# A change to a kernel

A Trainium2 kernel in raw Bass. Each change is traced through the code before it is run; then its result is given, and at the end why.

## The inputs

From the reference program:

~~~python
D_MODEL = 2048
BATCH = 1
SEQ = 256
DEPTH = 2
W_CONV = D_MODEL // 2
HEAD_DIM = 64
N_Q_HEADS = (D_MODEL // 2) // HEAD_DIM
N_KV_HEADS = N_Q_HEADS // 4
GQA_GROUP = N_Q_HEADS // N_KV_HEADS
W_ATT = N_Q_HEADS * HEAD_DIM
W_KV = N_KV_HEADS * HEAD_DIM
W_MIX = W_CONV + W_ATT
IN_SPLITS = [W_CONV, W_CONV, W_CONV, W_ATT, W_KV, W_KV, W_ATT]
W_IN = sum(IN_SPLITS)
CONV_WIDTH = 31
CONV_PAD = CONV_WIDTH // 2
WINDOW = 128
BLK = 128
NUM_BUCKETS = 32
MAX_DISTANCE = 128
PLE_DIM = 256
EPS = 1e-6
NEG = -1e30
N_MIXERS = 2
BLOCK = 128
NEG_INF = -1e30
RMS_EPS = 1e-6
FOX_HEAD_DIM = 64
FOX_HEADS = D_MODEL // FOX_HEAD_DIM
FOX_WIDTH = FOX_HEADS * FOX_HEAD_DIM
FOX_IN = 4 * FOX_WIDTH + FOX_HEADS
SWA_HEAD_DIM = 64
SWA_Q_HEADS = D_MODEL // SWA_HEAD_DIM
SWA_KV_HEADS = SWA_Q_HEADS // 8
SWA_GROUP = SWA_Q_HEADS // SWA_KV_HEADS
SWA_WINDOW = 128
SWA_WIDTH = SWA_Q_HEADS * SWA_HEAD_DIM
SWA_KV_WIDTH = SWA_KV_HEADS * SWA_HEAD_DIM
ROPE_THETA = 500000.0
def setup_inputs(seed=0):
    out = dict(first_inputs(seed))
    for name, value in second_inputs(seed + 1).items():
        if name != "x":
            out[name + "_2"] = value
    return out
def setup_inputs(seed=0):
    import zlib
    import numpy as np
    out = dict(_drawn_inputs(seed))
    spreads = {}
    factors = {'norm_g': 5.873,
     'conv_b': 4.519,
     'cln_g': 7.49,
     'cln_b': 8.0,
     'sink': 8.0,
     'pe_g': 4.456,
     'norm_g_2': 6.484,
     'swa_sinks_2': 35.066,
     'final_g_2': 7.501}
    for name, (base, spread) in spreads.items():
        noise = np.random.default_rng([zlib.crc32(name.encode()), seed]).standard_normal(out[name].shape)
        drawn = base * np.exp(spread * noise) if base else spread * noise
        out[name] = __import__('jax').numpy.asarray(drawn.astype(out[name].dtype))
    for name, factor in factors.items():
        out[name] = (out[name] * factor).astype(out[name].dtype)
    return out
~~~

## The kernel

This version passes the check below. Parts that the changes do not touch are left out, as marked.

~~~python
from contextlib import ExitStack, contextmanager
import numpy as np
import concourse.bass as bass
from concourse import mybir
F32 = mybir.dt.float32
F32R = mybir.dt.float32r
ALU = mybir.AluOpType
ACT = mybir.ActivationFunctionType
AX = mybir.AxisListType
P = 128
S = 256
D = 2048
KT = D // P
# ... lines 14 to 17 left out
PK = 2
PIECES = KT // PK
# ... lines 20 to 22 left out
QSCALE = float(HD) ** -0.5
# ... lines 24 to 51 left out
class Tally:
# ... lines 53 to 57 left out
    def inc(self, name, by=1):
        self.n[name] = self.n.get(name, 0) + by
        self.latest = name
        return self.sems[name], by
# ... lines 62 to 64 left out
    def again(self, name, back=0):
        v = self.n.get(name, 0) - back
        if v < 1:
            raise ValueError(f"a wait for {v} {name}")
        for reg, per in self.loops:
            if per.get(name):
                v = reg * per[name] + v
        return self.sems[name], v
    def see(self, name, by=1):
        self.skip(name, by)
        return self.again(name)
# ... lines 76 to 80 left out
    def loop(self, eng, name, turns):
        before = dict(self.n)
# ... lines 83 to 98 left out
def two_blocks(nc, x, p, norm_g, w_in, conv_w, conv_b, cln_g, cln_b, sink, rel_bias, w_out, w_pe, pe_g,
# ... lines 100 to 103 left out
    with ExitStack() as ctx:
        def sb(name, shape, dt=F32):
            return ctx.enter_context(nc.sbuf_tensor(name, [P] + shape, dt))
        def bank(name, n=1):
# ... lines 108 to 136 left out
        gains = sb("gains", [8, KT])
# ... lines 138 to 165 left out
        SB, TB, OB, MB = (AA[:, i * CH:(i + 1) * CH] for i in range(4))
        ACC = {0: G[0], 1: G[1], "S": AA[:, 0:2 * CH], "O": AA[:, 2 * CH:4 * CH]}
        def x_bank(g, n):
            return ((G[1][:, (n // 2) * CH:(n // 2 + 1) * CH], (SB, TB)[n // 2])[g % 2])[:, (n % 2) * S:(n % 2 + 1) * S]
# ... lines 170 to 173 left out
        names = """w_rounded w_split w_used gemm_free operand_ready
# ... lines 175 to 181 left out
            x_rounded y_rounded p_rounded masked ln_centred conv_gated keys_roped waited""".split()
# ... lines 183 to 205 left out
        def _(sp):
# ... lines 207 to 222 left out
            def chunk(w, col, order=INORDER, before=None):
                for n, i in enumerate(order):
                    if before and n in before:
                        before[n]()
                    load(w(PK * i, PK * i + PK, col))
# ... lines 228 to 231 left out
                def go():
                    cols = slice(g * CH, (g + 1) * CH)
                    sp.dma_start(u[:, :].rearrange("p (b d) -> p b d", b=NB)[:, :, cols],
                                 x[0].rearrange("(b p) d -> p b d", p=P)[:, :, cols]).then_inc(*t.dma(f"x_in{g}"))
# ... lines 236 to 256 left out
            for l in range(depth):
# ... lines 258 to 273 left out
                for n, c in enumerate(ORDER):
                    before = None
                    if l == 0 and n == 0:
                        before = {g: x_part(g) for g in range(4)} | {4: consts}
                    if n == 4:
                        before = {0: bias0}
                    if n == 7:
                        before = {4: bias1}
                    if n < 4:
                        chunk(lambda a, b, n: vg[:, a:b, :, n, :], n, before=before)
                    else:
                        chunk(wi, c, before=before)
# ... lines 286 to 293 left out
            def fox_part(part, g):
                return lambda a, b, c: fin[:, a:b, bass.ds(g * CH + part * D, CH)] if not isinstance(g, int) \
                    else fin[:, a:b, g * CH + part * D:g * CH + part * D + CH]
            def fox_bias(g):
                sp.wait_ge(*t.again("ck_out"))
                sp.sem_inc(sems["waited"], 1)
                sp.wait_ge(*t.again("maxed"))
                sp.sem_inc(sems["waited"], 1)
                src = ck_d.rearrange("(g c) s -> g c s", c=GH)[g]
# ... lines 303 to 309 stand in the diff
            load(fin[:, :, 4 * D:4 * D + FH])
            chunk(fox_part(1, 0), 0)
            def next_group(g):
                chunk(fox_part(0, g), 0, before={5: lambda: fox_bias(g)})
                chunk(fox_part(1, g), 0)
# ... lines 315 to 338 left out
            with t.loop(sp, "swa", 3) as g:
                chunk(wg_d, g, before={7: lambda: swa_keys(g)})
# ... lines 341 to 372 left out
        def _(pe):
# ... lines 374 to 418 left out
            def chunk(kind, x_, parity, work=None, ready=False, order=INORDER, pieces=PIECES, begin=True, end=True, back=1, halves=False):
# ... lines 420 to 429 left out
                work = work or {}
                for n, i in enumerate(order[:pieces]):
                    if ready and n % 2 == 0:
                        pe.wait_ge(*t.see("operand_ready"))
                    gemm_piece(kind, ACC[parity], xh, xl, n, i, begin and n == 0, end and n == pieces - 1,
                               [work.get(2 * n, ()), work.get(2 * n + 1, ())], halves and n == pieces - 1)
            XY = ((a_hi, a_lo), (b_hi, b_lo))
# ... lines 437 to 439 left out
            def stats(sums=1):
# ... lines 441 to 451 left out
            def spread_rs(roots=(diag,)):
                def go():
                    pe.wait_ge(*t.see("rs_ready"))
                    pe.wait_ge(*t.again(misc_reader[0]))
                    for i, root in enumerate(roots):
                        mm = pe.matmul(MB[:, i * S:(i + 1) * S], ones[:, :], root[:, :, :].rearrange("p b s -> p (b s)"),
                                       start=i == 0, stop=True, skip_group_check=True)
                    mm.then_inc(*t.inc("rs_spread"))
                    t.skip("rs_taken")
                    misc_reader[0] = "rs_taken"
                return go
# ... lines 463 to 495 left out
            def attend(kind, i, values):
                def go():
# ... lines 498 to 504 left out
                    for kb in range(NB):
                        n = [x[0] for x in pairs].index(kb)
                        first = pairs[n][1]
# ... lines 508 to 517 left out
            def heads(kind, values, at=0, extra=()):
                work = {}
# ... lines 520 to 528 left out
            def turn_x(g):
                def go():
# ... lines 531 to 533 left out
                    for n in range(4):
                        dst = x_bank(g, n)
# ... lines 536 to 538 left out
                    mm.then_inc(*t.inc("x_turned"))
                    t.skip("h_new")
                return go
            def turn_gains():
                pe.wait_ge(*t.see("gains_in", 16))
                n = depth * KT
                pe.transpose(MB[:, 0:n], vec_rows[0:n, :], ident[0:n, :][:, 0:n]).then_inc(*t.inc("gains_turned"))
                t.skip("gains_done")
            def turn_consts():
                pe.wait_ge(*t.see("consts_in", 16 * CONSTS))
                pe.wait_ge(*t.again("gains_done"))
# ... lines 550 to 554 left out
                for c in range(CC):
                    mm = pe.transpose(OB[:, c * n:(c + 1) * n], conv_rows[:, c * P:(c + 1) * P], ident[0:n, :][:, 0:n])
                mm.then_inc(*t.inc("vec_turned"))
                t.skip("vec_done")
# ... lines 559 to 568 stand in the diff
                flip = l % 2
                def turn_p():
                    pe.wait_ge(*t.see("p_in", 16))
                    pe.wait_ge(*t.again(misc_reader[0]))
# ... lines 573 to 579 left out
                def ln_sum(n):
                    def go():
                        pe.wait_ge(*t.see("ln_sum"))
# ... lines 583 to 595 left out
                def ln_spread():
                    pe.wait_ge(*t.see("ln_pow"))
                    pe.matmul(SB[:, 0:S], ones[:, :], diag2[:, :, :].rearrange("p b s -> p (b s)"), start=True,
                                    stop=True).then_inc(*t.inc("ln_spread"))
# ... lines 600 to 602 left out
                    return lambda j: keys(j)[:, g * S:(g + 1) * S]
                def values1(g):
                    return lambda j, kb: v[:, kb, (2 * g + j // 4) * HD:(2 * g + j // 4 + 1) * HD]
                def keys_there():
# ... lines 607 to 614 stand in the diff
                chunk("T", A, p1)
                chunk("T", A, p0, work=score_slots("full", keys1(0), 3, 3, keys_there))
                chunk("T", A, p1, work=heads("full", values1(0), 5))
                chunk("T", A, p0, work=score_slots("full", keys1(1), 3, 3, taken))
                chunk("T", A, p1, work=heads("full", values1(1), 6))
                chunk("T", A, p0)
                pe.wait_ge(*t.again("p_split"))
                for c in range(4):
# ... lines 623 to 629 stand in the diff
                for c in range(4):
                    chunk("T", A, (p1, p0)[c % 2], ready=c == 0)
                t.skip("h_new", 4)
            A, B = XY if depth % 2 == 0 else XY[::-1]
            chunk("T", A, 0, ready=True, work={11: [stats(2)], 15: [spread_rs((diag, diag2))]})
# ... lines 635 to 638 left out
            for k in range(KT):
                for m, (w, xx) in enumerate(((w_hi, A[0]), (w_lo, A[0]), (w_hi, A[1]))):
# ... lines 641 to 715 left out
            work = heads("causal", swa_values, 6)
# ... lines 717 to 728 left out
        def _(dve):
            t = Tally(sems, PER)
            def split():
                if not t.loops and t.n["w_split"] >= RING + TOTAL:
                    return
                slot = t.n["w_split"] % RING
                dve.wait_ge(*t.see("w_rounded"))
                dve.tensor_tensor(w_lo[:, slot, :], stage[:, slot, :], w_hi[:, slot, :].bitcast(F32), ALU.subtract).then_inc(*t.inc("w_split"))
            def chunk(hooks=None, pieces=PIECES):
                for i in range(pieces):
                    split()
                    for step in (hooks or {}).get(i, ()):
                        step()
            def evac(parity, how, pieces=PIECES):
                def go():
                    dve.wait_ge(*t.see("gemm_done", pieces))
                    dve.wait_ge(*t.again("gemm_free"))
                    how(g4(parity))
                return go
            def scaled(dst, k=1.0):
                def how(g):
                    dve.wait_ge(*t.own())
                    dve.scalar_tensor_tensor(out=dst, in0=g, scalar=k, in1=spread(rs[:, 0:S], 0, CT),
                                                op0=ALU.mult, op1=ALU.mult).then_inc(*t.inc("gemm_free"))
                return how
            def keys_values():
                def how(g):
                    dve.wait_ge(*t.own())
                    dve.tensor_tensor(kk[:, 0, :].rearrange("p (j s) -> p j s", j=2), g[:, 0:2, :],
                                         spread(rs[:, 0:S], 0, 2), ALU.mult).then_inc(*t.inc("dve_step"))
                    for b in range(NB):
                        dve.tensor_scalar(v[:, b, 0:S], g[:, 2 + b, :], rs[:, S + b:S + b + 1], None, ALU.mult).then_inc(*t.inc("gemm_free" if b else "dve_step"))
                return how
            def var():
                def go():
                    dve.wait_ge(*t.see("stat_done"))
                    dve.wait_ge(*t.own())
                    dve.tensor_scalar(rs[:, S:], MB[:, 0:NB], 1.0 / D, EPS, ALU.mult, ALU.add).then_inc(*t.inc("var_ready"))
# ... lines 767 to 777 left out
                    dve.tensor_tensor(s_[:, 0:2, :], s_[:, 0:2, :], s_[:, 2:4, :], ALU.add).then_inc(*t.inc("dve_step"))
# ... lines 779 to 782 left out
                        dve.tensor_tensor(s_[:, 0, :], s_[:, 0, :], s_[:, 1, :], ALU.add).then_inc(*t.inc("dve_step"))
# ... lines 784 to 786 left out
            def low(dst, g, gain):
                def go():
                    for k in range(4 * g, 4 * g + 4):
                        dve.wait_ge(*t.see("x_rounded"))
                        dve.scalar_tensor_tensor(out=dst[1][:, k, :], in0=h[:, k, :], scalar=gain(k),
                                                 in1=dst[0][:, k, :].bitcast(F32), op0=ALU.mult,
                                                 op1=ALU.subtract).then_inc(*t.inc("operand_ready" if k % 4 == 3 else "dve_step"))
                return go
# ... lines 795 to 813 left out
            def with_sink(sink_ap):
                def go():
                    dve.wait_ge(*t.own())
                    s8 = spread(sink_ap, 1, NB)
                    dve.tensor_tensor(top[:, :, :], mx[:, :, :], s8, ALU.max).then_inc(*t.inc("dve_step"))
                    dve.wait_ge(*t.own())
                    dve.tensor_scalar(nbias[:, :, :], top[:, :, :], -1.0, None, ALU.mult).then_inc(*t.inc("dve_step"))
                    dve.tensor_tensor(es[:, :, :], s8, top[:, :, :], ALU.subtract).then_inc(*t.inc("maxed"))
# ... lines 822 to 824 left out
            def norms(kind, lot):
                def go():
# ... lines 827 to 829 left out
                        dve.tensor_tensor(d, d, es[:, 4 * lot:4 * lot + 4, :], ALU.add).then_inc(*t.inc("dve_step"))
# ... lines 831 to 833 left out
                    for j in range(4 * lot, 4 * lot + 4, 2):
                        for b in range(NB):
                            c, n = score_cols("full" if kind == "full" else "causal", b)
                            w = uw[:, j:j + 2, c:c + n]
                            dve.tensor_tensor(w, w, spread(rden[:, j:j + 2, b], 1, n), ALU.mult).then_inc(
                                *t.inc("normed" if b else "dve_step", 2 if b else 1))
                return go
            def gated():
                dve.wait_ge(*t.see("gate_act"))
                dve.wait_ge(*t.own())
                for lot, src in enumerate((OB, MB)):
                    dve.wait_ge(*t.see("att_done", 4))
                    dve.tensor_tensor(gate[:, 2 * lot:2 * lot + 2, :], gate[:, 2 * lot:2 * lot + 2, :],
                                         src[:, :].rearrange("p (j s) -> p j s", j=2), ALU.mult).then_inc(*t.inc("mb_free" if lot else "ob_free"))
            def low_of(src, dst_hi, dst_lo):
                def go():
                    dve.wait_ge(*t.see("y_rounded"))
                    dve.tensor_tensor(dst_lo, src, dst_hi.bitcast(F32), ALU.subtract).then_inc(*t.inc("operand_ready"))
# ... lines 852 to 858 stand in the diff
                        for n, src in enumerate((SB, TB)):
                            k = 4 * g + 2 * n
                            dve.tensor_copy(h[:, k:k + 2, :], src[:, :].rearrange("p (j s) -> p j s", j=2)).then_inc(
                                *t.inc("h_new" if n else "dve_step"))
                return go
            def consts():
                dve.wait_ge(*t.see("vec_turned"))
                dve.tensor_copy(gains[:, depth:, :], MB[:, depth * KT:P].rearrange("p (a k) -> p a k", k=KT)).then_inc(*t.inc("dve_step"))
                dve.tensor_copy(cvec[:, :, :, :], MB[:, P:P + 3 * depth * CC].rearrange("p (a l c) -> p a l c", a=3, l=depth)).then_inc(*t.inc("dve_step"))
# ... lines 868 to 870 left out
                dve.tensor_tensor(relt, SB[0:16, :], band, ALU.add).then_inc(*t.inc("rel_bias_done"))
                dve.wait_ge(*t.own())
                dve.tensor_tensor(both_gains[:, :], gains[:, 4, :], gains[:, 5, :], ALU.mult).then_inc(*t.inc("dve_step"))
                t.skip("glu_zeroed")
# ... lines 875 to 891 stand in the diff
                p0, p1 = l % 2, 1 - l % 2
                def val_glu(n):
                    def how(g):
                        dve.wait_ge(*t.own())
                        for d, src, event in ((glu[:, 2 * n:2 * n + 2, PAD:PAD + S], g[:, 0:2, :], "dve_step"),
                                              (gate[:, 2 * (n % 2):2 * (n % 2) + 2, :], g[:, 2:4, :], "gemm_free")):
                            dve.scalar_tensor_tensor(out=d, in0=src, scalar=1.0, in1=spread(rs[:, 0:S], 0, 2),
                                                     op0=ALU.mult, op1=ALU.mult).then_inc(*t.inc(event))
                    return how
                def glu_mul(n):
                    def go():
                        dve.wait_ge(*t.see("gate_act"))
                        dve.wait_ge(*t.own())
                        d = glu[:, 2 * n:2 * n + 2, PAD:PAD + S]
                        dve.tensor_tensor(d, d, gate[:, 2 * (n % 2):2 * (n % 2) + 2, :], ALU.mult).then_inc(*t.inc("glu_done"))
                        dve.wait_ge(*t.own())
                    return go
                PAIRS = CC // 2
                def ln_add(i):
                    for n, c in enumerate((2 * i, 2 * i + 1)):
# ... lines 912 to 914 left out
                        dve.tensor_tensor(mean[:, :], cacc[:, 0, :] if i == 0 else mean[:, :], cacc[:, c, :], ALU.add).then_inc(
                            *t.inc("ln_sum" if c == CC - 1 else "dve_step"))
                    dve.wait_ge(*t.own())
                def taps(first, n):
                    def go():
                        for m in range(first, first + n):
# ... lines 921 to 924 left out
                            if k == 0:
                                dve.tensor_scalar(cacc[:, c, :], src, cw[:, c, l, 0:1], cvec[:, 0, l, c:c + 1],
                                                  ALU.mult, ALU.add).then_inc(*t.inc("dve_step"))
                            else:
                                dve.wait_ge(*t.again("dve_step", 1))
                                dve.scalar_tensor_tensor(out=cacc[:, c, :], in0=src, scalar=cw[:, c, l, k:k + 1],
                                                         in1=cacc[:, c, :], op0=ALU.mult, op1=ALU.add).then_inc(*t.inc("dve_step"))
                            if m == 2 * TAPS - 1:
# ... lines 933 to 940 stand in the diff
                        spent[0] += n
                    for i, steps in (after or {}).items():
                        hooks.setdefault(i, []).extend(steps)
                    chunk(hooks, pieces)
                def p_low():
                    dve.wait_ge(*t.see("p_rounded"))
                    dve.tensor_tensor(pe_lo[:, :, :], MB[:, :].rearrange("p (k s) -> p k s", k=2),
                                         pe_hi[:, :, :].bitcast(F32), ALU.subtract).then_inc(*t.inc("p_split"))
                if l:
                    tail.setdefault(7, []).append(var())
                chunk(tail)
                at = 2 if l else 3
                conv_chunk({at: [lambda: dve.wait_ge(*t.again("glu_zeroed")), take_rs, evac(p0, val_glu(0))], at + 1: [glu_mul(0)]}
                           | ({} if l else {1: [var()]}), (0, 0, 0, 3, 4, 4, 4, 4) if l else (0, 0, 0, 0, 4, 5, 5, 5))
                STEADY = (2, 4, 3, 4, 4, 4, 4, 3)
                conv_chunk({0: [evac(p1, val_glu(1))], 2: [glu_mul(1)]}, STEADY)
                conv_chunk({0: [evac(p0, val_glu(2))], 2: [glu_mul(2)], 4: [p_low]}, STEADY)
                conv_chunk({0: [evac(p1, val_glu(3))], 2: [glu_mul(3)]}, STEADY)
                def q_in(parity):
                    return evac(parity, scaled(q[:, :, :], QSCALE))
                def attention(g):
                    def bias_there():
                        dve.wait_ge(*t.see("bias_in", 16))
                    hooks = {}
                    for j in range(GH):
                        hooks.setdefault((1, 2, 4, 5)[j // 2], []).append(biased("full", j, bias_there))
                    hooks[6] = [with_sink(sinks[:, l * 16 + g * GH:l * 16 + (g + 1) * GH])]
                    return hooks
                def normed_heads():
# ... lines 970 to 982 stand in the diff
                def centre(s):
                    if s == 0:
                        dve.wait_ge(*t.see("ln_bc"))
                    dve.wait_ge(*t.own())
                    d = cacc[:, 4 * s:4 * s + 4, :]
                    dve.scalar_tensor_tensor(out=d, in0=spread(MB[:, 0:S], 0, 4), scalar=-1.0 / WC, in1=d,
                                             op0=ALU.mult, op1=ALU.add).then_inc(*t.inc("ln_centred"))
                def ln_total():
# ... lines 991 to 993 left out
                        dve.tensor_tensor(sq[:, 0:n, :], sq[:, 0:n, :], sq[:, n:2 * n, :], ALU.add).then_inc(*t.inc("dve_step"))
                        dve.wait_ge(*t.own())
                    dve.tensor_tensor(mean[:, :], sq[:, 0, :], sq[:, 1, :], ALU.add).then_inc(*t.inc("ln_sum"))
                def ln_var():
                    dve.wait_ge(*t.see("ln_bc"))
                    dve.wait_ge(*t.own())
                    dve.tensor_scalar(rs2[:, S:], SB[:, S:S + NB], 1.0 / WC, EPS, ALU.mult, ALU.add).then_inc(*t.inc("ln_used"))
                def ln_scale(s):
                    if s == 0:
                        dve.wait_ge(*t.see("ln_spread"))
                    dve.wait_ge(*t.own())
                    d = cacc[:, 4 * s:4 * s + 4, :]
                    dve.tensor_tensor(d, d, spread(SB[:, 0:S], 0, 4), ALU.mult).then_inc(*t.inc("ln_scaled"))
                def conv_gate(s):
# ... lines 1008 to 1011 left out
                    dve.tensor_tensor(d, d, z[s], ALU.mult).then_inc(*t.inc("conv_gated"))
# ... lines 1013 to 1024 left out
                def e_gain(g):
                    def go():
                        dve.wait_ge(*t.own())
                        for k in range(4 * g, 4 * g + 4):
                            dve.scalar_tensor_tensor(out=ue[:, k, :], in0=ue[:, k, :], scalar=gains[:, 2 + l, k:k + 1],
                                                        in1=rs[:, 0:S], op0=ALU.mult, op1=ALU.mult).then_inc(*t.inc("dve_step"))
# ... lines 1031 to 1040 left out
                def add_e(g):
                    def go():
                        t.skip("gemm_done", PIECES)
                        dve.wait_ge(*t.see("gemm_free"))
                        dve.wait_ge(*t.own())
                        dve.tensor_tensor(gate[:, :, :], gate[:, :, :], ue[:, 4 * g:4 * g + 4, :], ALU.mult).then_inc(*t.inc("dve_step"))
                        dve.wait_ge(*t.own())
                        d = h[:, 4 * g:4 * g + 4, :]
                        dve.tensor_tensor(d, d, gate[:, :, :], ALU.add).then_inc(*t.inc("h_new"))
# ... lines 1050 to 1056 left out
                tail = {0: [add_e(3)], 2: [low((b_hi_, b_lo_), 3, next_gain)], 3: [add_squares(3, i, sums) for i in range(sums)]}
            A, B = XY if depth % 2 == 0 else XY[::-1]
            def gained(g):
                def go():
                    for k in range(4 * g, 4 * g + 4):
                        dve.scalar_tensor_tensor(out=h[:, k, :], in0=h[:, k, :], scalar=gains[:, 4, k:k + 1], in1=rs2[:, 0:S],
                                                 op0=ALU.mult, op1=ALU.mult).then_inc(*t.inc("dve_step"))
                return go
            def var2():
                dve.wait_ge(*t.see("stat_done"))
                dve.wait_ge(*t.own())
                dve.tensor_scalar(rs2[:, S:], MB[:, 0:NB], 1.0 / D, EPS, ALU.mult, ALU.add).then_inc(*t.inc("dve_step"))
                dve.tensor_scalar(rs[:, S:], MB[:, NB:2 * NB], 1.0 / D, None, ALU.mult).then_inc(*t.inc("dve_step"))
# ... lines 1070 to 1072 left out
                dve.tensor_tensor(rs[:, S:], rs[:, S:], mx[:, 0, :], ALU.mult).then_inc(*t.inc("dve_step"))
# ... lines 1074 to 1079 left out
                dve.tensor_copy(rs2[:, 0:S], MB[:, S:2 * S]).then_inc(*t.inc("dve_step"))
# ... lines 1081 to 1085 left out
            def forget():
                dve.wait_ge(*t.see("gemm_done"))
                dve.wait_ge(*t.own())
                dve.tensor_tensor(lf_rows, OB[0:FH, 0:S], rs[0:FH, 0:S], ALU.mult).then_inc(*t.inc("dve_step"))
                dve.wait_ge(*t.see("consts2_in", 16 * 5))
                dve.wait_ge(*t.own())
                dve.tensor_scalar(lf_rows, lf_rows, bf, None, ALU.add).then_inc(*t.inc("dve_step"))
# ... lines 1093 to 1095 left out
                dve.tensor_scalar(lf_rows, lf_rows, 0.0, None, ALU.min).then_inc(*t.inc("dve_step"))
            def log_f():
                dve.wait_ge(*t.see("lf_ln"))
                dve.wait_ge(*t.own())
                dve.tensor_tensor(lf_rows, lf_rows, lf_scratch, ALU.subtract).then_inc(*t.inc("lf_done"))
# ... lines 1101 to 1103 left out
            def sums_out():
                dve.wait_ge(*t.see("cum_done"))
                dve.tensor_copy(ck[:, :, 0, :], OB[:, 0:NB * FH].rearrange("p (b h) -> p b h", b=NB)).then_inc(*t.inc("dve_step"))
                dve.tensor_scalar(nck, OB[0:FH, S:2 * S], -1.0, None, ALU.mult).then_inc(*t.inc("cum_used"))
            chunk({0: [take_rs2, forget, evac(0, scaled(q[:, :, :], QSCALE)), log_f], 2: [gained(0)], 3: [lf_by_token],
                   4: [gained(1)], 5: [sums_out], 6: [gained(2)], 7: [gained(3)]})
            def fox_attention(g):
                def v_in(acc):
                    dve.wait_ge(*t.own())
                    for b in range(NB):
                        dve.tensor_scalar(v[:, b, :], acc[:, 2 * b:2 * b + 2, :].rearrange("p a s -> p (a s)"),
                                             rs[:, S + b:S + b + 1], None, ALU.mult).then_inc(*t.inc("gemm_free" if b else "dve_step"))
                def fox_max():
                    dve.wait_ge(*t.own())
                    cq = ck[:, :, 0, part(g, GH)].rearrange("p b h -> p h b")
                    dve.tensor_tensor(top[:, :, :], mx[:, :, :], cq, ALU.add).then_inc(*t.inc("dve_step"))
                    dve.wait_ge(*t.own())
                    dve.tensor_tensor(nbias[:, :, :], cq, top[:, :, :], ALU.subtract).then_inc(*t.inc("maxed"))
                    t.skip("pt_done", GH)
                    t.skip("weights_ready", GH)
                hooks = {0: [evac(1, scaled(kk[:, :, :].rearrange("p a (b s) -> p (a b) s", b=2)))]}
                for j in range(GH):
                    hooks.setdefault(3 + j // 2, []).append(biased("fox", j, lambda: dve.wait_ge(*t.see("masked"))))
# ... lines 1127 to 1141 left out
            for g in range(4):
                hooks = {0: [add_h2(g % 2, g)], 1: [low(A, g, gain_of(6))], 2: [add_squares(g)]}
# ... lines 1144 to 1149 left out
            def turn_rotary(x_, n, banks, name):
                def go():
                    dve.wait_ge(*t.see("roped"))
                    dve.wait_ge(*t.own())
                    for i, src in enumerate(banks):
                        dve.tensor_tensor(turned[:, 2 * i:2 * i + 2, :], src[:, :].rearrange("p (j s) -> p j s", j=2),
                                             spread(rope[:, 1, :], 0, 2), ALU.mult).then_inc(*t.inc("s_free" if i else "rope_used"))
                    dve.tensor_tensor(x_, x_, spread(rope[:, 0, :], 0, n), ALU.mult).then_inc(*t.inc("dve_step"))
# ... lines 1158 to 1160 left out
            def swa_scores():
                hooks = {0: [evac(1, scaled(q[:, :, :], QSCALE))], 2: [turn_rotary(q[:, :, :], 4, (MB, SB), "q_roped")]}
# ... lines 1163 to 1180 left out
            def row_add(parity, c, blocks=range(NB), pieces=PIECES, event="gemm_done"):
                def go():
                    for b in blocks:
                        if b == blocks[0]:
                            dve.wait_ge(*t.see(event, pieces))
                        d = ROW[b][:, c * CH:(c + 1) * CH]
                        dve.tensor_tensor(d, d, G[parity][:, b * CH:(b + 1) * CH], ALU.add).then_inc(*t.inc("gemm_free" if b else "row_new"))
                return go
            def row_times(c, blocks=range(NB), event="dve_step"):
                def go():
                    for b in blocks:
                        d = ROW[b][:, c * CH:(c + 1) * CH]
                        dve.tensor_tensor(d, d, row_gain[:, c * CH:(c + 1) * CH], ALU.mult).then_inc(*t.inc(event))
# ... lines 1194 to 1198 left out
            def part_var():
                for i in (0, 2):
                    dve.tensor_tensor(mx[:, 0, :], den[:, 1, :] if i == 0 else mx[:, 0, :], den[:, i, :], ALU.add).then_inc(*t.inc("dve_step"))
                    dve.wait_ge(*t.own())
                dve.tensor_scalar(mx[:, 0, :], mx[:, 0, :], 1.0 / D, EPS, ALU.mult, ALU.add).then_inc(*t.inc("dve_step"))
            def row_var(b):
                squared(1)
                dve.wait_ge(*t.own())
                dve.scalar_tensor_tensor(out=rs[:, S + b:S + b + 1], in0=den[:, 3, b:b + 1], scalar=1.0 / D, in1=mx[:, 0, b:b + 1],
                                         op0=ALU.mult, op1=ALU.add).then_inc(*t.inc("var_ready"))
            def row_scale(b):
                dve.wait_ge(*t.see("rs_ready"))
                dve.wait_ge(*t.own())
                for at, end in ((0, CH), (CH, 3 * CH)):
                    d = ROW[b][:, at:end]
                    dve.tensor_scalar(d, d, rs[:, S + b:S + b + 1], None, ALU.mult).then_inc(*t.inc("out_scaled"))
# ... lines 1215 to 1226 left out
        def _(act):
# ... lines 1228 to 1240 left out
            def chunk(hooks=None, pieces=PIECES):
                for i in range(pieces):
                    rounded()
                    for step in (hooks or {}).get(i, ()):
                        step()
            def f_(out, in_, func, name="act_step", **kw):
                return act.activation(out, in_, func, **kw).then_inc(*t.inc(name))
            def high(dst, g, gain):
                def go():
                    for k in range(4 * g, 4 * g + 4):
                        f_(dst[0][:, k, :], h[:, k, :], ACT.Copy, "x_rounded", scale=gain(k))
                return go
            def square(g, src, first=True):
                def go():
                    act.wait_ge(*t.again("ssq_done", 1))
                    f_((gate, turned)[g % 2][:, :, :], src[:, 4 * g:4 * g + 4, :], ACT.Square, "sq_done")
                    t.skip("ssq_done")
                return go
            def two_squares(g):
                def go():
                    for i in range(2):
                        act.wait_ge(*t.again("ssq_done", 1))
                        for n in range(4):
                            k = 4 * g + n
                            f_((gate, turned)[i][:, n, :], h[:, k, :], ACT.Square, "sq_done" if n == 3 else "act_step",
                               scale=gains[:, 4, k:k + 1] if i else 1.0)
                        t.skip("ssq_done")
                return go
            def gain_of(n):
                return lambda k: both_gains[:, k:k + 1] if n == 4 else gains[:, n, k:k + 1]
            XY = ((a_hi, a_lo), (b_hi, b_lo))
            def exps(kind, heads_):
                def go():
                    for j in heads_:
                        if j == 0:
                            act.wait_ge(*t.see("maxed"))
                            act.wait_ge(*t.own())
                            if kind != "fox":
                                f_(es[:, :, :], es[:, :, :], ACT.Exp)
                        for b in range(NB):
                            c, n = score_cols("full" if kind == "full" else "causal", b)
                            d = uw[:, j, c:c + n]
                            f_(d, d, ACT.Exp, "weights_ready" if b else "act_step", bias=nbias[:, j, b:b + 1],
# ... lines 1284 to 1287 left out
                def go():
                    for j in heads_:
                        act.wait_ge(*t.see("pt_done"))
                        act.copy(pt[:, j % 2, 0:n], (TB, SB)[j % 2][:, 0:n]).then_inc(*t.inc("t_free"))
                return go
            def gate_silu(chunks):
                def go():
                    act.wait_ge(*t.see("gemm_free", chunks))
                    f_(gate[:, :, :], gate[:, :, :], ACT.Silu, "gate_act")
                return go
            def high_of(src, dst, event, n=1):
                def go():
                    act.wait_ge(*t.see(event, n))
                    act.copy(dst, src).then_inc(*t.inc("y_rounded"))
                return go
            fetch(ident[:, :], ident_c, "ident_in")
            fetch(vec_rows[0:depth * KT, :], norm_g.rearrange("l (k p) -> (l k) p", p=P), "gains_in")
            def h_wait():
# ... lines 1306 to 1324 stand in the diff
                p0, p1 = l % 2, 1 - l % 2
                act.wait_ge(*t.again("att_done"))
                fetch(pt[:, :, 0:S], p[l, 0].rearrange("(b s) d -> s b d", s=P), "p_in")
                def glu_sig(n):
                    def go():
                        act.wait_ge(*t.see("gemm_free"))
                        d = gate[:, 2 * (n % 2):2 * (n % 2) + 2, :]
                        f_(d, d, ACT.Sigmoid, "gate_act")
# ... lines 1333 to 1340 left out
                def az_silu(s):
                    def go():
                        act.wait_ge(*t.see("gemm_free"))
                        f_(z[s], z[s], ACT.Silu, "az_act")
                    return go
                def ln_squares(s):
                    def go():
                        act.wait_ge(*t.see("ln_centred"))
                        f_(glu[:, 4 * s:4 * s + 4, PAD:PAD + S], cacc[:, 4 * s:4 * s + 4, :], ACT.Square, "ln_sq")
                    return go
                def conv_silu(s):
                    def go():
                        act.wait_ge(*t.see("ln_scaled"))
                        for c in range(4 * s, 4 * s + 4):
                            f_(cacc[:, c, :], cacc[:, c, :], ACT.Silu, "conv_act" if c % 4 == 3 else "act_step",
                               scale=cvec[:, 1, l, c:c + 1], bias=cvec[:, 2, l, c:c + 1])
                    return go
                def take_e(c):
                    def go():
                        act.wait_ge(*t.see("gemm_done"))
                        act.wait_ge(*t.again("gemm_free"))
                        act.copy(ue[:, 4 * c:4 * c + 4, :], g4((p1, "S", p0, "O")[c])).then_inc(*t.inc("gemm_free"))
# ... lines 1363 to 1388 left out
                def gate_sig(c):
                    src = g4((p1, p0)[c % 2])
                    def go():
                        act.wait_ge(*t.see("gemm_done", PIECES))
                        act.wait_ge(*t.again("gemm_free"))
                        act.wait_ge(*t.again("ssq_done"))
                        act.wait_ge(*t.own())
                        f_(gate[:, :, :], src, ACT.Sigmoid, "gemm_free")
                    return go
                last = l == depth - 1
                squares = two_squares if last else lambda g: square(g, h)
                next_gain = gain_of(4 if last else l + 1)
                chunk({0: [square(0, ue)], 1: [square(1, ue)]}, HP)
                chunk({1: [h_high(0)], 2: [square(2, ue)], 3: [square(3, ue)]}, HP)
# ... lines 1403 to 1405 left out
                for g in range(3):
                    chunk({0: [gate_sig(g)], 2: [h_wait, squares(g)], 4: [high(B, g, next_gain)]})
                tail = {0: [gate_sig(3)], 1: [h_wait, high(B, 3, next_gain)], 2: [squares(3)]}
            A, B = XY if depth % 2 == 0 else XY[::-1]
# ... lines 1410 to 1414 left out
            def lf_log():
                act.wait_ge(*t.see("lf_step"))
                f_(lf_scratch, lf_scratch, ACT.Exp, scale=-1.0)
                act.wait_ge(*t.own())
                f_(lf_scratch, lf_scratch, ACT.Ln, "lf_ln", bias=1.0)
            def sums_out():
                act.wait_ge(*t.see("cum_used"))
# ... lines 1422 to 1428 stand in the diff
                chunk({0: [exps("fox", (2, 3, 4, 5))], 1: [exps("fox", (6, 7))], 3: [copy_turned("fox", (0, 1))],
                       4: [copy_turned("fox", (2, 3))], 5: [copy_turned("fox", (4, 5))], 6: [copy_turned("fox", (6, 7))]})
                chunk({0: [gate_silu(3)], 1: [high_of(gate[:, :, :], B[0][:, part(g, CT), :], "mb_free")]})
            with t.loop(act, "fox", 3) as g:
# ... lines 1433 to 1436 left out
            for g in range(4):
                def added():
                    act.wait_ge(*t.see("gemm_free"))
                steps = [added, high(A, g, gain_of(6)), square(g, h)]
# ... lines 1441 to 1453 left out
                def go():
                    act.wait_ge(*t.see("rows_turned"))
                    for b, src in enumerate((SB, TB)):
                        act.copy(ROW[b][:, g * CH:(g + 1) * CH], src[:, :]).then_inc(*t.inc("rows_copied" if b else "act_step"))
# ... lines 1458 to 1472 left out
                def go():
                    for b in range(NB):
                        act.wait_ge(*t.see("gemm_free" if b else "row_new"))
                        act.wait_ge(*t.own())
                        f_(turned[:, 2 * b:2 * b + 2, :].rearrange("p a s -> p (a s)"), ROW[b][:, c * CH:(c + 1) * CH],
                           ACT.Square, "row_sq", accum_out=den[:, c, b:b + 1])
# ... lines 1479 to 1484 left out
            for b in range(NB):
# ... lines 1486 to 1488 left out
                act.activation(d, d, ACT.Copy, scale=rs[:, S + b:S + b + 1]).then_inc(*t.inc("act_step"))
# ... lines 1490 to 1492 left out
        def _(pool):
# ... lines 1494 to 1500 left out
            def inverse_root(x_, diagonal, event, name):
# ... lines 1502 to 1504 left out
                pool.tensor_tensor(diagonal, spread(ident[:, :], 0, NB), spread(x_, 1, P), ALU.mult).then_inc(*t.inc(name))
# ... lines 1506 to 1514 left out
            pool.tensor_tensor(rs[:, S:], rs[:, S:], rs2[:, S:], ALU.mult).then_inc(*t.inc("pool_step"))
            pool.tensor_tensor(diag2[:, :, :], spread(ident[:, :], 0, NB), spread(rs2[:, S:], 1, P), ALU.mult).then_inc(*t.inc("pool_step"))
            pool.wait_ge(*t.own())
            pool.tensor_tensor(diag[:, :, :], spread(ident[:, :], 0, NB), spread(rs[:, S:], 1, P), ALU.mult).then_inc(*t.inc("rs_ready"))
# ... lines 1519 to 1575 left out
~~~

## The check

Each version is built for the chip and then run in the instruction-level simulator with its race detector on. The run must end, and the outputs must be finite and agree with the reference within bounds. A version can fail by a data race, a semaphore race, a deadlock, NaN or inf, wrong values, a read of memory that it has not written, or a refusal by the build. The simulator fills memory that was never written with NaN and refuses most reads of bytes that still belong to an earlier tile. The race detector takes semaphore waits and drains, with what follows from them, as order. Queue order serves between TensorE's matmuls and transposes, except in the row-tile case below; on another engine it does not order a compute instruction's write after an earlier compute instruction's read, whatever the distance. It also counts as data races, when nothing orders them, two engines on one PSUM bank and 32-partition quadrant, reads included; two matmuls from different row tiles of one tiling mode into one bank and quadrant; and two Pool instructions in which different Q7 cores both read or both write the same 16 partitions, the cores being counted from each operand's start partition. A wait on an engine's compute instruction covers its earlier compute instructions. Most reads of SBUF or PSUM bytes last written under another tensor's name are refused, padding included.

## Change 1, to the kernel above

~~~diff
--- before.py
+++ after.py
@@ -303,7 +303,7 @@
                 for i, b in enumerate((0, 0, 1)):
                     sp.dma_start(cm[:, :, i * P:(i + 1) * P], row_to_partitions(src[:, b * P:(b + 1) * P], P)).then_inc(*t.dma("bias_in"))
             def fox_attention(g, first=False):
-                chunk(fox_part(2, g), 0, before={3: lambda: fox_bias(0)} if first else None)
+                chunk(fox_part(2, g), 0, before={4: lambda: fox_bias(0)} if first else None)
                 chunk(fox_part(3, g), 0)
                 t.skip("maxed")
             chunk(fox_part(0, 0), 0)
@@ -559,10 +559,9 @@
                 pe.matmul(SB[0:16, :], relb, onehot, start=True, stop=True).then_inc(*t.inc("rel_ready"))
                 t.skip("rel_bias_done")
             pe.wait_ge(*t.see("ident_in", 16))
+            turn_gains()
             turn_x(0)()
-            turn_gains()
             turn_x(1)()
-            turn_x(2)()
             pe.wait_ge(*t.again("ones_set"))
             for l in range(depth):
                 A, B = (XY, XY[::-1])[l % 2]
@@ -607,8 +606,8 @@
                     taken()
                     pe.wait_ge(*t.see("keys_swapped", 32))
                 p0, p1 = flip, 1 - flip
-                chunk("T", A, p0, ready=True, work={15: [stats()]} if l else {1: [turn_x(3)], 10: [turn_consts]})
-                chunk("T", A, p1, work={3: [spread_rs()]} if l else {2: [stats()], 5: [spread_rs()]})
+                chunk("T", A, p0, ready=True, work={15: [stats()]} if l else {3: [turn_x(2)], 5: [turn_x(3)], 10: [turn_consts]})
+                chunk("T", A, p1, work={3: [spread_rs()]} if l else {2: [stats()], 6: [spread_rs()]})
                 chunk("T", A, p0)
                 chunk("T", A, p1, work={2: [turn_p]})
                 chunk("KV", A, p0)
@@ -623,7 +622,7 @@
                     chunk("T", (pe_hi, pe_lo), (p1, "S", p0, "O")[c], pieces=1, back=(1, 2, 2, 3)[c])
                 for c in range(4):
                     chunk("T", B, (p1, p0)[c % 2], ready=c == 0, order=ATT_HALF, pieces=HP, back=1 if c else 3,
-                          work={1: {1: [ln_sum(0)]}, 2: {1: [ln_sum(1)], 5: [ln_spread]}}.get(c))
+                          work={1: {2: [ln_sum(0)]}, 2: {2: [ln_sum(1)], 6: [ln_spread]}}.get(c))
                 for c in range(4):
                     chunk("T", B, (p1, p0)[c % 2], ready=c == 0, order=CONV_HALF, pieces=HP,
                           work={1: [stats()], 6: [spread_rs()]} if c == 2 else None)
@@ -852,7 +851,6 @@
                 return go
             def x_new(g):
                 def go():
-                    dve.wait_ge(*t.see("x_turned"))
                     if g % 2 == 0:
                         dve.tensor_copy(h[:, 4 * g:4 * g + 4, :], g4(1)).then_inc(*t.inc("h_new"))
                     else:
@@ -875,17 +873,28 @@
             def gain_of(n):
                 return lambda k: both_gains[:, k:k + 1] if n == 4 else gains[:, n, k:k + 1]
             XY = ((a_hi, a_lo), (b_hi, b_lo))
-            x_new(0)()
+            def x_low(g):
+                def go():
+                    dve.wait_ge(*t.see("x_turned"))
+                    for n in range(4):
+                        k = 4 * g + n
+                        if n % 2 == 0:
+                            dve.wait_ge(*t.see("x_rounded", 2))
+                        dve.scalar_tensor_tensor(out=XY[0][1][:, k, :], in0=x_bank(g, n), scalar=gains[:, 0, k:k + 1],
+                                                 in1=XY[0][0][:, k, :].bitcast(F32), op0=ALU.mult,
+                                                 op1=ALU.subtract).then_inc(*t.inc("operand_ready" if n == 3 else "dve_step"))
+                return go
             dve.wait_ge(*t.see("gains_turned"))
             dve.tensor_copy(gains[:, 0:depth, :], MB[:, 0:depth * KT].rearrange("p (a k) -> p a k", k=KT)).then_inc(*t.inc("gains_done"))
+            dve.wait_ge(*t.again("gains_done"))
+            x_low(0)()
             split()
-            dve.wait_ge(*t.again("gains_done"))
-            low(XY[0], 0, gain_of(0))()
+            x_low(1)()
+            split()
+            x_new(0)()
             x_new(1)()
             split()
-            low(XY[0], 1, gain_of(0))()
-            split()
-            tail = {0: [x_new(2)], 1: [low(XY[0], 2, gain_of(0))], 2: [x_new(3)], 3: [low(XY[0], 3, gain_of(0))],
+            tail = {1: [x_low(2), x_new(2)], 2: [x_low(3), x_new(3)],
                     4: [add_squares(0)], 5: [consts, add_squares(1)], 6: [add_squares(2), add_squares(3)]}
             for l in range(depth):
                 (a_hi_, a_lo_), (b_hi_, b_lo_) = (XY, XY[::-1])[l % 2]
@@ -933,8 +942,9 @@
                                 ln_add(i)
                     return go
                 spent = [0]
-                def conv_chunk(hooks, counts, pieces=PIECES, after=None):
+                def conv_chunk(hooks, counts, pieces=PIECES, ahead=None, after=None):
                     hooks = {k: list(s) for k, s in hooks.items()}
+                    hooks |= ahead or {}
                     for i, n in enumerate(counts):
                         n = min(n, CC * TAPS - spent[0])
                         hooks.setdefault(i, []).append(taps(spent[0], n))
@@ -970,13 +980,13 @@
                     return {0: [norms("full", 0)], 1: [norms("full", 1)]}
                 def low_att(g):
                     return low_of(gate[:, :, :], b_hi_[:, 8 + 4 * g:12 + 4 * g, :], b_lo_[:, 8 + 4 * g:12 + 4 * g, :])
-                conv_chunk({0: [evac(p0, keys_values())]}, (2, 3, 3, 4, 4, 3, 3, 3), after={7: [q_in(p1)]})
-                conv_chunk(attention(0), (2, 0, 0, 3, 0, 0, 3, 3), after={7: [q_in(p0)]})
+                conv_chunk({0: [evac(p0, keys_values())]}, (2, 3, 3, 4, 4, 3, 3, 3), ahead={7: [q_in(p1)]})
+                conv_chunk(attention(0), (2, 0, 0, 3, 0, 0, 3, 3), ahead={7: [q_in(p0)]})
                 conv_chunk(normed_heads(), (0, 0, 4, 4, 4, 4, 4, 2))
                 conv_chunk({0: [evac(p1, scaled(gate[:, :, :]))]} | attention(1), (0, 0, 0, 4, 0, 0, 3, 4),
                            after={1: [gated], 2: [low_att(0)]})
                 conv_chunk({0: [evac(p0, scaled(gate[:, :, :]))] + normed_heads()[0], 1: normed_heads()[1]}, (0, 0, 4, 4, 4, 4, 4, 2))
-                conv_chunk({0: [gated, low_att(1), evac(p1, scaled(z[0]))]}, (1, 3, 4, 4, 4, 4, 4, 4), after={7: [evac(p0, scaled(z[1]))]})
+                conv_chunk({0: [gated, low_att(1), evac(p1, scaled(z[0]))]}, (1, 3, 4, 4, 4, 4, 4, 4), ahead={7: [evac(p0, scaled(z[1]))]})
                 conv_chunk({}, (2, 3, 3, 3), 4)
                 t.skip("gemm_done", 4)
                 t.skip("gemm_free", 4)
@@ -1306,19 +1316,24 @@
                 act.wait_ge(*t.see("h_new"))
             act.wait_ge(*t.again("ones_set"))
             f_(es[:, 0, 0:1], ones[:, 0:1], ACT.Copy)
+            def x_high(g):
+                def go():
+                    act.wait_ge(*t.see("x_turned"))
+                    for n in range(4):
+                        k = 4 * g + n
+                        f_(XY[0][0][:, k, :], x_bank(g, n), ACT.Copy, "x_rounded", scale=gains[:, 0, k:k + 1])
+                return go
+            act.wait_ge(*t.see("gains_done"))
+            x_high(0)()
             rounded()
-            h_wait()
-            act.wait_ge(*t.see("gains_done"))
-            high(XY[0], 0, gain_of(0))()
+            x_high(1)()
             rounded()
-            h_wait()
-            high(XY[0], 1, gain_of(0))()
             rounded()
             def rel_table():
                 act.wait_ge(*t.see("rel_bias_done"))
                 fetch(rel_d, relt, "rel_out")
-            tail = {0: [h_wait, high(XY[0], 2, gain_of(0))], 2: [h_wait, high(XY[0], 3, gain_of(0))], 3: [square(0, h)],
-                    4: [square(1, h)], 5: [square(2, h)], 6: [square(3, h)], 7: [rel_table]}
+            tail = {1: [x_high(2)], 2: [x_high(3)], 3: [h_wait, square(0, h)],
+                    4: [h_wait, square(1, h)], 5: [h_wait, square(2, h)], 6: [h_wait, square(3, h)], 7: [rel_table]}
             for l in range(depth):
                 B = XY[1 - l % 2]
                 A = XY[l % 2]
@@ -1422,7 +1437,7 @@
                 fetch(ck_d, nck, "ck_out")
             chunk(tail)
             rounded()
-            chunk({0: [lf_log], 6: [sums_out]})
+            chunk({0: [lf_log], 5: [sums_out]})
             t.skip("gemm_free")
             def fox_attention(g):
                 chunk({7: [exps("fox", (0, 1))]})
~~~

### Trace

1. The hunks, in order.
 - SP: `fox_bias(0)` moves from before piece 3 to before piece 4 of the first V chunk; touches `ck_out`, `maxed`, `cm`, `bias_in`.
 - PE start: `turn_gains` comes first (MB). `turn_x(0)` and `turn_x(1)` follow (G[1]; SB, TB). `turn_x(2)` leaves the prologue.
 - PE layer 0: `turn_x(2)` in slot 3, `turn_x(3)` in slot 5; `spread_rs` goes from slot 5 to 6 of the next chunk.
 - PE: `ln_sum` goes from slot 1 to 2 twice, and `ln_spread` from 5 to 6.
 - DVE: `x_new` loses its `x_turned` wait. New `x_low` reads `x_bank`, `gains` and a_hi, and writes a_lo.
 - DVE: `conv_chunk` gains `ahead`, used for `q_in` twice and for z[1].
 - ACT: new `x_high` reads `x_bank` and writes a_hi. The `h_wait` calls move to the squares.
 - ACT: `sums_out` goes from hook 6 to 5.

2. Counts. `x_rounded`: ACT increments 4 per group, 16 in all. DVE sees 2 at n=0 and 2 at n=2, so 16, as the old `low` did. `x_turned`: DVE sees 4 in `x_low`, ACT sees 4. `h_new`: ACT still sees 4, at hooks 3, 4, 5 and 6. Prologue pieces: ACT still has three `rounded()` and DVE three `split()`, so both keep a lead of three. Totals agree.

3. Do ACT and DVE read one PSUM bank together? For g=0, n=0,1 lie in the first bank of G[1] and n=2,3 in the second. DVE starts n=0 after `t.see("x_rounded", 2)`, so ACT's two reads of the first bank are complete. ACT may then read the second bank while DVE reads the first. DVE enters the second after four increments. For g=1 the pair is SB and TB, with waits for 6 and 8. `x_new(0)` and `x_new(1)` follow both `x_low` calls, so ACT has left those banks. For g=2 the values are 10 and 12, for g=3 14 and 16. Closed by `if n % 2 == 0`, which falls on the bank boundary.

4. Does `x_new` read a bank before PE fills it? `x_low(0)` waited `x_turned` 1 and `x_low(1)` waited 2, both before `x_new(0)`. In the tail each `x_new(g)` follows `x_low(g)` in the same list. Closed.

5. May `turn_x(2)` overwrite G[1] too early? Its waits, lines 531 to 533, are left out. The calls stay in order 0, 1, 2, 3 and each does `t.skip("h_new")`, so each wait keeps its former value. The earlier prologue already reused G[1] for group 2 and needed `x_new(0)`, which is `h_new` 1. That instruction now stands behind `x_low(0)`, which itself waited for ACT's reads, so the same value covers all three readers. `turn_x(3)` with `h_new` 2 likewise covers SB and TB.

6. Chunk p1 of layer 0 writes G[1] after group 2 stood there. PE sees `operand_ready` at n=0, 2, 4, 6; the fourth comes from `x_low(3)`, which is issued after `x_new(2)` on DVE. A wait on an engine's compute instruction covers its earlier compute instructions, and ACT's reads of group 2 precede `x_low(2)` through `x_rounded`. Closed.

7. `turn_consts` writes SB in slot 10, which is piece 5, before the fourth `operand_ready`. Its guard against `x_new(3)` must be in lines not shown; `x_new(3)` was already SB's and TB's last reader there. The order `x_low(3)`, `x_new(3)` keeps it last, and ACT's reads of SB and TB precede it. No printed line breaks this guard.

8. Is there a cycle in the start-up? `turn_gains` needs `gains_in`, a DMA ACT issues before its waits. ACT then needs `gains_done`, from DVE, from PE. `x_low(0)` gives `operand_ready` 1. PE piece 0 and piece 1 run, with `turn_x(2)` in piece 1 (slots 2, 3), needing x_in2, issued by SP before piece 2's load. `turn_x(3)` sits in piece 2 and needs x_in3, issued before piece 3's load, and `h_new` 2, which DVE gives before its tail. ACT hook 1 rounds index 4 and takes x_turned 3; DVE hook 1 splits index 4 and runs `x_low(2)`, giving `operand_ready` 3 for PE piece 4. Hook 2 gives `operand_ready` 4 for piece 6. Neither `x_high` waits for a later piece. No cycle.

9. Squares. ACT hook 3 waits `h_new` 1 and squares h group 0; hook 6 waits 4. DVE's `add_squares(0)` is at hook 4, and (2), (3) at hook 6. ACT square(2) at hook 5 needs the sum of DVE hook 4; square(3) at hook 6 needs DVE hook 5, which needs `vec_turned` from PE piece 5. That piece needs `operand_ready` 3 and split 5, besides the waits in `turn_consts`. Closed.

10. Operands. ACT reads PSUM with a `[P,1]` SBUF scale; DVE takes one PSUM tensor and one SBUF tensor. The Trainium skill's PSUM page allows one PSUM tensor input per VectorE instruction. `gains[:, 0, …]` is written by the copy that fires `gains_done`, which both engines wait on. The values of a_hi and a_lo come from the same numbers that `h` copies.

11. `spread_rs` in slot 6 is piece 11 counted from 0. DVE's `var()` is at hook 1 after split 12, and `take_rs` at hook 3 after split 14, so the weights of piece 11 are split before DVE waits for `rs_spread`. Stats stays in slot 2, earlier. Closed.

12. LN slots, with att-half pieces numbered 0 to 15. `ln_sum(0)` is now in piece 5, `ln_sum(1)` in 9, `ln_spread` in 11. With a lead of three, DVE may wait for them from hooks 2, 6 and 8. The printed l=0 tap counts sum to 233 of 248 before the half, so the first `ln_sum` comes inside the half's first hooks. DVE's placement of `ln_var` and `ln_scale` is left out (1031 to 1040). `ln_var` before hook 6, or `ln_scale` before hook 8, would be a cycle; the chain centre, squares, total, var, power must come first, which points to later hooks. Slot 6 exists, as four pieces have slots 0 to 7. This one stays slightly open.

13. `hooks |= ahead` replaces a key. Is key 7 occupied? Call one has key 0; `attention(0)` has 1, 2, 4, 5, 6; the z call has 0. Nothing is lost, and taps are appended after. `conv_chunk({}, …, 4)` still binds `pieces`.

14. Taps wait `t.again("dve_step", 1)`, the tap two back. The evacuation inserted ahead increments `gemm_free`, so the count still names the same channel's tap. `scaled` first waits `t.own()`, covering earlier DVE accesses. The old q of group 0 has been read by the scores, since the `biased` hooks up to 5 have consumed them. PE's completion of the chunk does not depend on hook 7's taps. Closed.

15. Fox. ACT hook 5 has rounded up to V piece 0 and waits `cum_used`, from DVE hook 5, whose split of V piece 0 is satisfied. DVE was already stopped at that hook. SP stops only before V piece 4, so V pieces 0 to 3 can load first. The bias DMA is still issued before piece 4, while DVE's fox hook 3 needs split of piece 6. No cycle.

16. Weighing. No printed line gives a fault. The riskiest new access is DVE's read of `x_bank` beside ACT's; `dve.wait_ge(*t.see("x_rounded", 2))` closes it by bank. What remains are the unseen guards of `turn_x` and `turn_consts`, and the LN hooks. The forecast is a pass, with deadlock at the LN slots as the leading alternative.

Verdict before the run: it passes the check (chance of passing: 85 in 100).

### Result

The version passed the check. It also gave the right result on a Trainium2 chip.

## Why change 1 passed

A near version failed with a data race:

~~~text
PsumBankConflict: PSUM bank conflict (core 0): DVE READ(g1) and the earlier Activation READ(g1) both use PSUM bank 2, partitions 0-31, and nothing orders them: the earlier instruction is Activation instruction #5 and engine DVE is only synchronized with Activation instructions through #4.
Prior Instruction I-18375 : ACT Activation out=[dt.float32r@a_hi_set+256:[[4096, 128], [1, 256]]] in=[dt.float32@g1_set+256:[[1024, 128], [1, 256]], 0, dt.float32@gains_set+1:[[128, 128], [1, 1]], 0] func=ActivationFunctionType.Copy  update:S[x_rounded]++1
[cut]
~~~

From that version to this one:

~~~diff
--- before.py
+++ after.py
@@ -879,5 +879,6 @@
                     for n in range(4):
                         k = 4 * g + n
-                        dve.wait_ge(*t.see("x_rounded"))
+                        if n % 2 == 0:
+                            dve.wait_ge(*t.see("x_rounded", 2))
                         dve.scalar_tensor_tensor(out=XY[0][1][:, k, :], in0=x_bank(g, n), scalar=gains[:, 0, k:k + 1],
                                                  in1=XY[0][0][:, k, :].bitcast(F32), op0=ALU.mult,
~~~

The easiest place to break is the new double reading of `x_bank`: ACT in `x_high` and DVE in `x_low` both read the same PSUM tiles. `x_bank` puts columns n=0,1 in one bank and n=2,3 in the next. The rule comes from the check and from the Trainium skill's PSUM page: two engines on one bank and quadrant collide, reads included.

`if n % 2 == 0` with `t.see("x_rounded", 2)` makes DVE wait until ACT has finished both reads of a bank. At n=0 the count is 2 and ACT may be in the second bank; at n=2 it is 4. For group 1 the counts are 6 and 8, then 10 and 12, 14 and 16.

The near version waited for one `x_rounded` per column. Its message names ACT's read `g1_set+256`, writing `a_hi_set+256`, which is n=1, as instruction #5, with DVE synchronized only through #4. DVE's first read of that bank had therefore waited only for ACT's n=0. The differing lines are exactly that wait. Reuse of the banks by PE is kept behind both readers because `x_new(g)` stands after `x_low(g)` and `turn_x` counts `h_new`; the wait inside `turn_x` is not printed.

The trace in hindsight. Step 3 decided it: it tied the wait of two to the bank boundary, and step 16 named that same access as the riskiest. Recounted: 16 `x_rounded`, three `rounded()` and three `split()`, 233 taps before the half, LN slots in pieces 5, 9 and 11.

Steps 5 and 7 rested on left-out guards of `turn_x` and `turn_consts`, and step 12 on the unprinted hooks of `ln_var` and `ln_scale`. The simulator run shows no race or deadlock there. The chip run gave the right result, which does not by itself prove each of those guards.

To carry over. When a change makes a second engine read a PSUM tile that another engine also reads, check that its wait covers all of the first engine's accesses to that bank and quadrant, not only the one column whose result it needs.
